# A change to a kernel

A Trainium2 kernel in Tile for eight cores. Each change is traced through the code before it is run; then its result is given, and at the end why.

## The inputs

From the reference program:

~~~python
D_MODEL = 1024
BATCH = 1
SEQ = 256
DEPTH = 4
HEAD_DIM = 64
N_HEADS = D_MODEL // HEAD_DIM
SWA_KV_HEADS = max(1, N_HEADS // 8)
N_MIXERS = 3
SB_BLOCK = 128
MOBA_BLOCK = 256
MOBA_TOPK = 3
MOBA_QCHUNK = 16
SWA_WINDOW = 128
ROPE_THETA = 10000.0
D_FF = -(-8 * D_MODEL // (3 * 256)) * 256
EPS = 1e-6
kernel_name = "hybrid_sb_moba_swa_adaln_trunk"
_drawn_inputs = setup_float32
def setup_float32(seed: int = 0) -> dict:
    key = jax.random.key(0)
    ks = jax.random.split(key, 20)
    d = D_MODEL
    hd = N_HEADS * HEAD_DIM
    n_sb, n_moba, n_swa = (DEPTH + 2) // 3, (DEPTH + 1) // 3, DEPTH // 3
    def nrm(k, shape, scale):
        return jax.random.normal(k, shape, jnp.float32) * scale
    return {
        "x": nrm(ks[0], (BATCH, SEQ, d), 1.0),
        "c": nrm(ks[1], (BATCH, d), 1.0),
        "ada_w": nrm(ks[2], (DEPTH, d, 6 * d), 0.5 * d ** -0.5),
        "ada_b": nrm(ks[3], (DEPTH, 6 * d), 0.02),
        "norm_gain": 1.0 + nrm(ks[4], (DEPTH, 2, d), 0.02),
        "ffn_w_gate": nrm(ks[5], (DEPTH, d, D_FF), d ** -0.5),
        "ffn_w_up": nrm(ks[6], (DEPTH, d, D_FF), d ** -0.5),
        "ffn_w_down": nrm(ks[7], (DEPTH, D_FF, d), D_FF ** -0.5),
        "sb_w_in": nrm(ks[8], (n_sb, d, 3 * hd), d ** -0.5),
        "sb_w_out": nrm(ks[9], (n_sb, hd, d), hd ** -0.5),
        "moba_w_in": nrm(ks[10], (n_moba, d, 3 * hd), d ** -0.5),
        "moba_qk_gain": 1.0 + nrm(ks[11], (n_moba, 2, HEAD_DIM), 0.02),
        "moba_w_out": nrm(ks[12], (n_moba, hd, d), hd ** -0.5),
        "swa_w_in": nrm(ks[13], (n_swa, d, (N_HEADS + 2 * SWA_KV_HEADS) * HEAD_DIM), d ** -0.5),
        "swa_qk_gain": 1.0 + nrm(ks[14], (n_swa, 2, HEAD_DIM), 0.02),
        "swa_sinks": nrm(ks[15], (n_swa, N_HEADS), 0.5),
        "swa_w_out": nrm(ks[16], (n_swa, hd, d), hd ** -0.5),
    }
def setup_float32(seed=0):
    import zlib
    import numpy as np
    out = dict(_drawn_inputs(seed))
    spreads = {}
    factors = {'norm_gain': 4.028, 'moba_qk_gain': 8.0, 'swa_qk_gain': 8.0, 'swa_sinks': 200.0}
    for name, (base, spread) in spreads.items():
        noise = np.random.default_rng([zlib.crc32(name.encode()), seed]).standard_normal(out[name].shape)
        drawn = base * np.exp(spread * noise) if base else spread * noise
        out[name] = __import__('jax').numpy.asarray(drawn.astype(out[name].dtype))
    for name, factor in factors.items():
        out[name] = (out[name] * factor).astype(out[name].dtype)
    return out
def setup_inputs():
    return {k: jnp.asarray(v).astype(jnp.bfloat16) for k, v in setup_float32(0).items()}
~~~

## The kernel

This version passes the check below.

~~~python
import numpy as np
import concourse.bass as bass
from concourse import mybir
F32 = mybir.dt.float32
F16 = mybir.dt.float16
BF = mybir.dt.bfloat16
I32 = mybir.dt.int32
A = mybir.AluOpType
AF = mybir.ActivationFunctionType
ALL = ("core_a", "core_b", "hbm")
RG = [list(range(8))]
L = 4
EPS = 1e-6
NEG = -1e30
KIND = ["sb", "moba", "swa", "sb"]
def input_shard_spec():
    return {
        "ada_w": (None, None, ALL),
        "ada_b": (None, ALL),
        "ffn_w_gate": (None, None, ALL),
        "ffn_w_up": (None, None, ALL),
        "ffn_w_down": (None, ALL, None),
        "sb_w_out": (None, ALL, None),
        "moba_w_out": (None, ALL, None),
        "swa_w_out": (None, ALL, None),
        "swa_sinks": (None, ALL),
    }
def _tables():
    p = np.arange(128)
    ident = np.eye(128, dtype=np.float32)
    blk = np.where((p[:, None] // 64) == np.arange(2)[None, :], 16.0, 0.0).astype(np.float32)
    perm = np.where(p[:, None] == (p[None, :] ^ 32), 1.0, 0.0).astype(np.float32)
    d = p % 64
    inv = (1.0 / (np.float32(10000.0) ** (np.arange(0, 64, 2, dtype=np.float32) / np.float32(64)))).astype(np.float32)
    ang = (np.arange(256, dtype=np.float32)[None, :] * inv[d % 32][:, None]).astype(np.float32)
    cos = np.cos(ang).astype(np.float32)
    sin = (np.sin(ang) * np.where(d < 32, -1.0, 1.0)[:, None]).astype(np.float32)
    first = ident
    second = np.concatenate([perm, cos, sin, blk], 1)
    neg = np.float32(NEG)
    qk_strict = np.where(p[None, :] < p[:, None], 0, neg)
    qk_causal = np.where(p[None, :] <= p[:, None], 0, neg)
    qk_prev = np.where(p[None, :] > p[:, None], 0, neg)
    masks = np.concatenate([qk_strict, qk_prev, qk_causal], 1).astype(np.float32)
    return first, second, masks
def kernel(tc, ins, outs):
    nc = tc.nc
    from contextlib import ExitStack
    with ExitStack() as es:
        Trunk(tc, nc, ins, outs[0], es).run()
ORDER = ""
def op(engine, us, then=0.15, chain=True, need=(), at=()):
    return engine, us, then, chain, (need,) if isinstance(need, str) else need, at
def schedule(streams, fill, marks, order):
    free = {"P": 1.2}
    live = {i: [0.0, g, next(g), []] for i, g in enumerate(streams)}
    def ready(e):
        at = [e[3][k] for k in e[2][5]]
        return max((at or [e[0]]) + [marks[m] for m in e[2][4]])
    def start(e):
        return max(ready(e), free.get(e[2][0], 0.0))
    picks = iter(order)
    while live:
        i = next(picks, None)
        if i is None:
            able = [i for i, e in live.items() if all(m in marks for m in e[2][4])]
            i = min(able, key=lambda i: (start(live[i]), i))
        i = int(i)
        e = live[i]
        engine, us, then, chain, _, _ = e[2]
        idle, t = free.get(engine, 0.0), start(e)
        if engine == "P" and i < 2 and t - idle > FILL_MIN:
            fill(int((t - idle - FILL_SLACK) / FILL_US))
        free[engine] = t + us
        e[3].append(t + us + then)
        if chain:
            e[0] = max(e[0], t + us + then)
        try:
            e[2] = e[1].send(len(e[3]) - 1)
            while isinstance(e[2], str):
                name, _, late = e[2].partition("@")
                marks[name] = e[0] + float(late or 0)
                e[2] = next(e[1])
        except StopIteration:
            del live[i]
FILL_US = 0.135
FILL_MIN = 0.5
FILL_SLACK = 0.3
QUAD = (7.091405209067359, -3.3344031195074244, 4.997372877061841)
CUBE = (10.20238086349761, -4.20187921757607, 7.000817927935437, -6.993052927619673)
class Trunk:
    def __init__(self, tc, nc, ins, out, es):
        self.tc, self.nc, self.ins, self.out, self.es = tc, nc, ins, out, es
        self.const = es.enter_context(tc.sbuf_pool(name="const", bufs=1))
        self.wpool = es.enter_context(tc.sbuf_pool(name="wpool", bufs=1))
        self.adap = es.enter_context(tc.sbuf_pool(name="adap", bufs=2))
        self.workp = es.enter_context(tc.sbuf_pool(name="work", bufs=1))
        self.psum = [es.enter_context(tc.psum_pool(name=f"psum{s}", bufs=4 - s)) for s in range(2)]
        mpool = es.enter_context(tc.psum_pool(name="mpsum", bufs=1))
        self.misc = mpool.tile([128, 256], F32, name="misc")
        self.ada = [None] * L
        self.win = [None] * L
        self.wo = [None] * L
        self.wg = [None] * L
        self.wu = [None] * L
        self.wd = [None] * L
    def ps(self, s, shape, dt, name):
        return self.psum[s].tile(shape, dt, tag=f"ps{s}", name=name)
    def work(self, s, shape, dt, name):
        return self.workp.tile(shape, dt, tag=f"{name}{s}", name=name)
    def c(self, shape, dt, name):
        return self.const.tile(shape, dt, name=name)
    def piece(self, dst, src, hold=True):
        if hold:
            self.nc.gpsimd.memset(dst[(slice(0, 1),) * len(dst.shape)], 0.0)
        self.nc.sync.dma_start(out=dst, in_=src)
    def ada_pieces(self, l, parts=4):
        self.ada[l] = self.adap.tile([128, 8, 768], BF, tag="ada", name=f"ada{l}")
        src = self.ins["ada_w"][l].rearrange("(k p) n -> p k n", p=128)
        n = 8 // parts
        return [(self.ada[l][:, n * i : n * i + n, :], src[:, n * i : n * i + n, :]) for i in range(parts)]
    def qk_pieces(self, l):
        w = self.win[l] = self.wpool.tile([128, 8, 384], BF, name=f"win{l}")
        kind, pid = KIND[l], self.pid
        src = self.ins[kind + "_w_in"][l // 3].rearrange("(k p) n -> p k n", p=128)
        out = [(w[:, :, 0:128], src[:, :, bass.ds(pid * 128, 128)])]
        if kind == "swa":
            out += [(w[:, :, 128 + 64 * h : 192 + 64 * h], src[:, :, bass.ds(self.gid * 64 + 1024, 64)]) for h in range(2)]
        else:
            out.append((w[:, :, 128:256], src[:, :, bass.ds(pid * 128 + 1024, 128)]))
        return out
    def v_pieces(self, l):
        w = self.win[l]
        kind = KIND[l]
        src = self.ins[kind + "_w_in"][l // 3].rearrange("(k p) n -> p k n", p=128)
        if kind == "swa":
            out = [(w[:, :, 256 + 64 * h : 320 + 64 * h], src[:, :, bass.ds(self.gid * 64 + 1152, 64)]) for h in range(2)]
        else:
            out = [(w[:, :, 256:384], src[:, :, bass.ds(self.pid * 128 + 2048, 128)])]
        self.wo[l] = self.wpool.tile([128, 1024], BF, name=f"wo{l}")
        return out + [(self.wo[l][:], self.ins[kind + "_w_out"][l // 3])]
    def up_pieces(self, l):
        out = []
        self.wg[l], self.wu[l], _ = self.ffn_buf[l % 2]
        for t, nm in ((self.wg[l], "ffn_w_gate"), (self.wu[l], "ffn_w_up")):
            src = self.ins[nm][l].rearrange("(k p) n -> p k n", p=128)
            out += [(t[:, 4 * i : 4 * i + 4, 0:352], src[:, 4 * i : 4 * i + 4, :]) for i in range(2)]
        return out
    def down_pieces(self, l):
        t = self.wd[l] = self.ffn_buf[l % 2][2]
        src = self.ins["ffn_w_down"]
        return [(t[:, i, :], src[l, 128 * i : 128 * i + 128, :]) for i in range(2)] + [(t[0:96, 2, :], src[l, 256:352, :])]
    def loader(self):
        def load(pieces, mark, need=()):
            for p in pieces:
                n = p[0].shape[-1]
                us = 128 * p[0].free_size() * 2 / 360e3 * (2 if n <= 128 else 1.06 if n < 512 else 1) + 0.03
                h = yield op("G", 0.06, 1.05, need=need)
                self.piece(*p)
                yield op("Q", us, -1.0, at=(h,))
            yield mark + "@2.0"
        for l in range(L):
            if l:
                yield from load(self.qk_pieces(l), f"qk{l}")
            vs = self.v_pieces(l)
            yield from load(vs[:-1], f"v{l}", () if l else ("first",))
            yield from load(vs[-1:], f"out{l}")
            if l == 0:
                self.nc.gpsimd.dma_start(out=self.masks[:], in_=self.masks_d[:, :])
                h = yield op("G", 0.06, 1.05)
                self.small_loads()
                yield op("Q", 1.0, -1.0, at=(h,))
                yield "small@2.0"
            f = (f"ffn{l - 2}0", f"ffn{l - 2}1") if l > 1 else ()
            yield from load(self.up_pieces(l), f"up{l}", f)
            yield from load(self.down_pieces(l), f"down{l}", f)
            if l + 1 < L:
                if l:
                    yield op("Q", 0.0, 0.0, need=f"mod{l - 1}" if l > 1 else ())
                yield from load(self.ada_pieces(l + 1, 8), f"ada{l + 1}")
    def small_loads(self):
        nc, ins, c = self.nc, self.ins, self.c
        self.second = second = c([128, 642], F32, "second")
        self.piece(second[:], self.second_d[:, :])
        self.perm = second[:, 0:128]
        self.cosT = second[:, 128:384]
        self.sinT = second[:, 384:640]
        self.blk = c([128, 2], F16, "blk")
    def setup(self):
        nc, ins, c = self.nc, self.ins, self.c
        first_np, second_np, masks_np = _tables()
        first_d = nc.inline_tensor(first_np, name="tab_first")
        self.second_d = nc.inline_tensor(second_np, name="tab_second")
        self.masks_d = nc.inline_tensor(masks_np, name="tab_masks")
        c8 = c([8, 128], BF, "c8")
        nc.sync.dma_start(out=c8[:], in_=ins["c"][0].rearrange("(a b) -> a b", a=8))
        ppid = nc.gpsimd.partition_id()
        xin = self.xin = c([32, 1024], BF, "xin")
        for s in range(2):
            nc.gpsimd.dma_start(out=xin[16 * s : 16 * s + 16, :], in_=ins["x"][0, bass.ds(ppid * 16 + 128 * s, 16), :])
        self.ident_t = c([128, 128], F32, "ident")
        ident = self.ident = self.ident_t[:]
        adab = c([24, 128], BF, "adab")
        gain = c([64, 128], BF, "gain")
        ada = iter(self.ada_pieces(0))
        self.piece(*next(ada), hold=False)
        nc.sync.dma_start(out=self.ident_t[:], in_=first_d[:, :])
        self.piece(*next(ada), hold=False)
        nc.sync.dma_start(out=adab[:], in_=ins["ada_b"][:, :].rearrange("l (j p) -> (l j) p", p=128))
        self.piece(*next(ada), hold=False)
        nc.sync.dma_start(out=gain[:], in_=ins["norm_gain"][:, :, :].rearrange("l n (c p) -> (l n c) p", p=128))
        self.piece(*next(ada), hold=False)
        self.pid = nc.sync.partition_id()
        self.gid = self.pid // 4
        qk = self.qk_pieces(0)
        self.piece(*qk[0], hold=False)
        k_dst, k_src = qk[1]
        self.piece(k_dst[:, 0:4, :], k_src[:, 0:4, :], hold=False)
        self.late_k = [(k_dst[:, 4:8, :], k_src[:, 4:8, :])]
        self.warm = c([128, 256], BF, "warm")
        nc.vector.memset(self.warm[:], 1.0)
        ident16 = self.ident16 = c([128, 128], F16, "ident16")
        identb = self.identb = c([128, 128], BF, "identb")
        onesb = self.onesb = c([128, 128], BF, "onesb")
        nc.vector.memset(onesb[:], 1.0 / 1024)
        self.epsm = c([128, 2, 128], BF, "epsm")
        nc.vector.memset(self.epsm[:], 0.0)
        for a, q in enumerate((QUAD, CUBE)):
            left = np.float32(EPS * q[0])
            for row in range(3):
                top = np.float32((left.view(np.uint32) + np.uint32(0x8000) & np.uint32(0xFFFF0000)).view(np.float32))
                nc.vector.memset(self.epsm[32 * row : 32 * row + 1, a, :], float(top))
                left = np.float32(left - top)
        self.ones16 = c([128, 16], BF, "ones16")
        nc.vector.memset(self.ones16[:], 1.0)
        ce = c([8, 128], F32, "ce")
        nc.scalar.activation(ce[:], c8[:], AF.Tanh, scale=0.5)
        nc.vector.tensor_scalar(ce[:], ce[:], 0.5, 0.5, A.mult, A.add)
        nc.vector.tensor_tensor(ce[:], ce[:], c8[:], A.mult)
        pc = self.ps(0, [128, 8], F32, "pc")
        nc.tensor.transpose(pc[:], ce[:], ident[0:8, 0:8])
        cc2 = self.cc2 = c([128, 8, 2], F16, "cc2")
        nc.vector.tensor_copy(cc2[:, :, 0], pc[:])
        nc.vector.tensor_tensor(cc2[:, :, 1], pc[:], cc2[:, :, 0], A.subtract)
        gr = self.gr = c([8, 64], BF, "gr")
        for a, nm in enumerate(("moba_qk_gain", "swa_qk_gain")):
            nc.sync.dma_start(out=gr[4 * a : 4 * a + 2, :], in_=ins[nm][0])
            for u in range(2):
                nc.sync.dma_start(
                    out=gr[4 * a + 2 : 4 * a + 4, 32 * u : 32 * u + 32], in_=ins[nm][0, :, 32 - 32 * u : 64 - 32 * u]
                )
        sinkb = self.sinkb = c([128, 2], BF, "sinkb")
        nc.sync.dma_start(out=sinkb[:], in_=ins["swa_sinks"][:, :].to_broadcast([128, 2]))
        masks = self.masks = c([128, 384], BF, "masks")
        self.zero1 = c([128, 1], F32, "zero1")
        nc.vector.memset(self.zero1[:], 0.0)
        self.sk, self.qz, self.vz = [], [], []
        for s in range(2):
            t = c([128, 2, 128 * (s + 1) + 1], F32, f"sk{s}")
            nc.gpsimd.memset(t[:], 1.0)
            self.sk.append(t)
            t = c([128, 2, 128], F32, f"qz{s}")
            nc.gpsimd.memset(t[:], 0.0)
            self.qz.append(t)
            t = c([128, 2, 192], F16, f"vz{s}")
            nc.gpsimd.memset(t[:], 0.0)
            self.vz.append(t)
        self.kT = c([128, 256], F32, "kT")
        self.ffn_buf = []
        for b in range(2):
            w = [c([128, 8, 384], BF, f"wg{b}"), c([128, 8, 384], BF, f"wu{b}"), c([128, 3, 1024], BF, f"wd{b}")]
            self.ffn_buf.append(w)
            for t in w[:2]:
                nc.gpsimd.memset(t[:, :, 352:384], 0.0)
            nc.gpsimd.memset(w[2][96:128, 2, :], 0.0)
        def two(nm, shape, dt):
            return [c(shape, dt, f"{nm}{s}") for s in range(2)]
        self.hgA = two("hgA", [128, 8, 8, 16], F16)
        self.hgL = two("hgL", [128, 8, 8, 16], F16)
        self.hgF = two("hgF", [128, 8, 8, 16], F16)
        self.rsA = [two(f"rsA{s}", [128, 8, 64], F16) for s in range(2)]
        self.rsF = [two(f"rsF{s}", [128, 8, 64], F16) for s in range(2)]
        self.modall = [c([128, 8, 6], F32, f"mod{l}") for l in range(L)]
        shared = [t[:] for t in (*self.hgA, *self.hgL, *self.hgF, *sum(self.rsA + self.rsF, []), *self.modall)]
        self.cc = self.es.enter_context(self.tc.collective(replica_groups=RG, shared_outs=shared, sems=60))
        self.sem_i = 0
        self.mod = [c([128, 6, 8], F32, f"modl{l}") for l in range(L)]
        self.G = [c([128, 2, 8], F32, f"G{l}") for l in range(L)]
        self.mym = [c([128, 6], F32, f"mym{l}") for l in range(L)]
        nc.vector.tensor_copy(identb[:], ident)
        nc.vector.tensor_copy(ident16[:], ident)
        pt = self.ps(0, [128, 24], BF, "pt")
        nc.tensor.transpose(pt[:], adab[:], identb[0:24, 0:24])
        self.adabT = c([128, 24], F32, "adabT")
        nc.vector.tensor_copy(self.adabT[:], pt[:])
        pm = self.ps(0, [128, 6, 2], F32, "pm")
        self.matvec_rows(pm, 0, range(0, 4))
        self.own_tokens()
        gens, rsts = [], []
        for s in range(2):
            sq = self.work(s, [128, 128], BF, "sq")
            nc.scalar.activation(sq[:], self.xo[s][:], AF.Square, scale=QUAD[0] ** 0.5)
            pms = self.mean_square(s, sq)
            rst = self.work(s, [128, 16], F32, "rst")
            rsts.append((rst, *self.root_tiles(s, 16, "rq")))
            gens.append(self.rsqrt(pms, *rsts[s][1:], QUAD))
        self.matvec_rows(pm, 0, range(4, 6))
        pg = self.ps(1, [128, 64], BF, "pg")
        nc.tensor.transpose(pg[:], gain[:], identb[0:64, 0:64])
        self.gainT = c([128, 64], F32, "gainT")
        self.matvec_rows(pm, 0, range(6, 8))
        for _ in zip(*gens):
            pass
        for g in gens:
            next(g, None)
        nc.vector.tensor_copy(self.gainT[:], pg[:])
        self.mod_send(0, pm, self.late_k[0][0])
        self.xr = []
        for s, (rst, y, _, p) in enumerate(rsts):
            nc.vector.scalar_tensor_tensor(rst[:], p[:], QUAD[2], y[:], A.add, A.mult)
            xr = self.work(s, [128, 8, 16], F32, "xg")
            nc.vector.tensor_tensor(
                xr[:], self.xo[s][:].rearrange("p (c t) -> p c t", c=8),
                rst[:].unsqueeze(1).to_broadcast([128, 8, 16]), A.mult,
            )
            self.xr.append(xr)
        self.mod_finish(0, (0,))
    def first_send(self, s):
        nc = self.nc
        xr = self.xr[s]
        h = yield op("D", 0.2)
        nc.vector.tensor_tensor(xr[:], xr[:], self.bc_t(self.G[0][:, 0, :]), A.mult)
        h16 = self.work(s, [128, 8, 16], F16, "h16")
        sh = self.bc_t(self.modall[0][:].rearrange("p r j -> p (r j)")[:, 0:8])
        h = yield op("D", 0.2)
        nc.vector.tensor_tensor(h16[:], xr[:], sh, A.add)
        yield from self.send(self.hgA[s][:], h16[:], False, at=(h,), repeat="R p c t -> S p R c t")
        if s == 0:
            yield "first"
        l16 = self.work(s, [128, 8, 16], F16, "l16")
        h = yield op("D", 0.2, at=(h,))
        nc.vector.tensor_tensor(xr[:], xr[:], sh, A.add)
        h = yield op("D", 0.2)
        nc.vector.tensor_tensor(l16[:], xr[:], h16[:], A.subtract)
        yield from self.send(self.hgL[s][:], l16[:], repeat="R p c t -> S p R c t")
    def send(self, dst, src, chain=True, us=0.75, at=(), **kw):
        h = yield op("G", 0.35, 0.15, chain, at=at)
        self.exchange(dst, src, **kw)
        return (yield op("Q", us, 0.4, chain, at=(h,)))
    def own_tokens(self):
        nc = self.nc
        self.xo = [self.c([128, 128], F32, f"xo{s}") for s in range(2)]
        pxt = self.ps(0, [128, 8, 32], BF, "pxo")
        for i in range(8):
            nc.tensor.transpose(pxt[:, i, :], self.xin[:, 128 * i : 128 * i + 128], self.identb[0:32, 0:32])
        for s in range(2):
            nc.vector.tensor_copy(
                self.xo[s][:].rearrange("p (c t) -> p c t", c=8), pxt[:, :, 16 * s : 16 * s + 16]
            )
    def rope_setup(self):
        nc = self.nc
        gr2 = self.c([8, 2, 64], BF, "gr2")
        self.rope = {}
        yield op("D", 0.1, 0.1, False, need="small")
        nc.vector.tensor_copy(self.blk[:], self.second[:, 640:642])
        yield op("D", 0.1, need="small")
        nc.vector.tensor_copy(gr2[:], self.gr[:].unsqueeze(1).to_broadcast([8, 2, 64]))
        pgr = self.ps(1, [128, 8], BF, "pgr")
        yield op("P", 0.03, 0.2)
        nc.tensor.transpose(pgr[:], gr2[:].rearrange("p h d -> p (h d)"), self.identb[0:8, 0:8])
        gT = self.c([128, 8], F32, "gT")
        yield op("D", 0.1, 0.2)
        nc.vector.tensor_copy(gT[:], pgr[:])
        self.nsink = self.c([128, 2], F32, "nsink")
        yield op("D", 0.1, 0.2)
        nc.vector.tensor_scalar(self.nsink[:], self.sinkb[:], -1.0, None, A.mult)
        for a, kind in enumerate(("moba", "swa")):
            rc = self.c([128, 2, 256], F32, f"rc{a}")
            rs_ = self.c([128, 2, 256], F32, f"rs{a}")
            for i in range(2):
                sc = 0.125 if i == 0 else 1.0
                yield op("G", 0.45, 0.4, need="small")
                nc.gpsimd.tensor_scalar(rc[:, i, :], self.second[:, 128:384], gT[:, 4 * a + i : 4 * a + i + 1], sc, A.mult, A.mult)
                yield op("G", 0.45, 0.4)
                nc.gpsimd.tensor_scalar(rs_[:, i, :], self.second[:, 384:640], gT[:, 4 * a + 2 + i : 4 * a + 3 + i], sc, A.mult, A.mult)
            self.rope[kind] = (rc, rs_)
    def exchange(self, dst, src, **kw):
        sem = self.cc.sems[self.sem_i]
        self.sem_i += 1
        inc = self.cc.remote_dma_broadcast_einops(dst, src, remote_sem=sem, **kw)
        self.cc.wait_inc(sem, inc, acquire=[dst])
    def mod_matvec(self, l):
        pm = self.ps(0, [128, 6, 2], F32, "pm")
        self.matvec_rows(pm, l, range(8))
        return pm
    def matvec_rows(self, pm, l, rows):
        for k in rows:
            for j in range(6):
                self.nc.tensor.matmul(
                    pm[:, j, :], lhsT=self.ada[l][:, k, 128 * j : 128 * j + 128], rhs=self.cc2[:, k, :],
                    start=k == 0 and j == 0, stop=k == 7, skip_group_check=True,
                )
    def mod_send(self, l, pm, hold=None):
        dst = self.mym[l][:]
        self.nc.vector.tensor_tensor(dst, pm[:, :, 0], self.adabT[:, 6 * l : 6 * l + 6], A.add)
        if hold is not None:
            self.nc.vector.tensor_copy(hold[0:1, 0, 0:1], dst[0:1, 0:1])
            self.nc.sync.dma_start(out=hold, in_=self.late_k[0][1])
        self.nc.vector.tensor_tensor(dst, dst, pm[:, :, 1], A.add)
        self.exchange(self.modall[l][:], dst, repeat="R p j -> S p R j")
    def mod_finish(self, l, parts=(0, 1)):
        nc, mod = self.nc, self.mod[l]
        src = self.modall[l][:].rearrange("p r j -> p (r j)").rearrange("p (v c) -> p v c", c=8)
        for n in range(2):
            if n in parts:
                nc.vector.scalar_tensor_tensor(
                    self.G[l][:, n, :], src[:, 3 * n + 1, :], 1.0,
                    self.gainT[:, 16 * l + 8 * n : 16 * l + 8 * n + 8], A.add, A.mult,
                )
        if 1 in parts:
            nc.vector.tensor_copy(mod[:], src)
            nc.vector.tensor_scalar(mod[:, 5, :], mod[:, 5, :], 0.5, None, A.mult)
    def root_tiles(self, s, n, nm):
        return [self.work(s, [128, n], F32, nm + a) for a in ("y", "r", "p")]
    def rsqrt(self, a, y, r, p, poly):
        nc = self.nc
        yield op("D", 0.08, 0.12)
        nc.vector.tensor_scalar(
            y[:].bitcast(I32), a.bitcast(I32), -0.5, float(0x5F3759DF - (1 << 31 if len(poly) == 4 else 0)), A.mult, A.add
        )
        yield op("D", 0.08, 0.12)
        nc.vector.tensor_tensor(r[:], y[:], y[:], A.mult)
        yield op("D", 0.08, 0.12)
        nc.vector.tensor_tensor(r[:], r[:], a, A.mult)
        for i, b in enumerate(poly[1:-1]):
            yield op("D", 0.08, 0.12)
            nc.vector.scalar_tensor_tensor(p[:], p[:] if i else r[:], b, r[:], A.add, A.mult)
    def mean_square(self, s, sq):
        pms = self.ps(s, [128, 16], F32, "pms")[:]
        self.add_eps(pms, 0)
        for i in range(8):
            self.nc.tensor.matmul(
                pms, lhsT=self.onesb[:], rhs=sq[:, 16 * i : 16 * i + 16], start=False, stop=i == 7, skip_group_check=True
            )
        return pms
    def add_eps(self, dst, a):
        self.nc.tensor.matmul(
            dst, lhsT=self.epsm[:, a, :], rhs=self.ones16[:, 0 : dst.shape[-1]], start=True, stop=False, skip_group_check=True
        )
    def bc_t(self, ap8):
        return ap8.unsqueeze(2).to_broadcast([128, 8, 16])
    def norm_send(self, l, n, s, dst, squares, mark=None):
        nc = self.nc
        x3 = self.xo[s][:].rearrange("p (c t) -> p c t", c=8)
        sq, hs = squares
        xg = self.work(s, [128, 8, 16], F32, "xg")
        hg = yield op("G", 0.36, 0.12, False, f"mod{l}" if l and n == 0 else ())
        nc.gpsimd.tensor_tensor(xg[:], x3, self.bc_t(self.G[l][:, n, :]), A.mult)
        yield op("P", 0.25, 0.2, at=hs)
        pms = self.mean_square(s, sq)
        y, r, p = self.root_tiles(s, 16, "rq")
        for i, o in enumerate(self.rsqrt(pms, y, r, p, QUAD)):
            h = yield o
            if i == 0:
                hy = h
            if i == 1:
                hg = yield op("G", 0.36, 0.14, False, at=(hy, hg))
                nc.gpsimd.tensor_tensor(xg[:], xg[:], y[:].unsqueeze(1).to_broadcast([128, 8, 16]), A.mult)
        yield op("D", 0.2, at=(h, hg))
        nc.vector.scalar_tensor_tensor(xg[:], p[:].unsqueeze(1).to_broadcast([128, 8, 16]), QUAD[2], xg[:], A.add, A.mult)
        h16 = self.work(s, [128, 8, 16], F16, "h16")
        yield op("D", 0.2)
        nc.vector.tensor_tensor(h16[:], xg[:], self.bc_t(self.mod[l][:, 3 * n, :]), A.add)
        if mark:
            yield mark
        yield from self.send(dst[:], h16[:], repeat="R p c t -> S p R c t")
    def residual(self, l, n, s, rs, hq):
        nc = self.nc
        x, t = self.xo[s], self.work(s, [128, 128], F32, "rt")
        sq = self.work(s, [128, 128], BF, "sq")
        hs = []
        for b in range(2):
            pr = self.ps(s, [128, 64], F32, f"pr")
            f = slice(64 * b, 64 * b + 64)
            h = yield op("P", 0.27, 0.2, at=(hq[b],))
            for r in range(8):
                nc.tensor.matmul(pr[:], lhsT=self.ident16[:], rhs=rs[b][:, r, :], start=r == 0, stop=r == 7, skip_group_check=True)
            h = yield op("D", 0.14, 0.13, at=(h,))
            nc.vector.tensor_tensor(
                t[:, f].rearrange("p (c t) -> p c t", c=4), pr[:].rearrange("p (c t) -> p c t", c=4),
                self.mod[l][:, 3 * n + 2, 4 * b : 4 * b + 4].unsqueeze(2).to_broadcast([128, 4, 16]), A.mult,
            )
            h = yield op("D", 0.14, 0.15, at=(h,))
            nc.vector.tensor_tensor(x[:, f], x[:, f], t[:, f], A.add)
            if n == 1 and l + 1 == L:
                yield from self.store(s, b, h)
            else:
                hs.append((yield op("A", 0.14, 0.16, False, at=(h,))))
                nc.scalar.activation(sq[:, f], x[:, f], AF.Square, scale=QUAD[0] ** 0.5)
        return sq, tuple(hs)
    def store(self, s, b, at):
        nc = self.nc
        pf = self.ps(s, [16, 512], F32, "pf")
        h = yield op("P", 0.3, 0.2, False, at=(at,))
        for i in range(4):
            j = 4 * b + i
            nc.tensor.transpose(pf[:, 128 * i : 128 * i + 128], self.xo[s][:, 16 * j : 16 * j + 16], self.ident)
        o16 = self.work(s, [16, 512], BF, f"ob{b}")
        h = yield op("A", 0.48, 0.15, False, at=(h,))
        nc.scalar.copy(o16[:], pf[:])
        dst = self.rsA[s][b][:].rearrange("p r f -> p (r f)").bitcast(BF)
        yield from self.send(dst, o16[:], at=(h,), us=0.38, repeat="R p f -> S (R p) f")
        nc.sync.dma_start(out=self.out[0, 128 * s : 128 * s + 128, 512 * b : 512 * b + 512], in_=dst)
    def send_partial(self, s, mms, dst, mark):
        nc = self.nc
        y16 = [self.work(s, [128, 8, 4, 16], F16, f"y16{b}") for b in range(2)]
        py = [self.ps(s, [128, 4, 128], F32, "py") for _ in range(2)]
        n = len(mms)
        hp, hq = {}, []
        for k, (mm, at) in enumerate(mms):
            for b in range(2):
                hp[b] = yield op("P", 0.28, 0.2, False, at=at)
                for i in range(4):
                    mm(4 * b + i, py[b][:, i, :], k == 0 and i == 0, k == n - 1)
        for b in range(2):
            o = y16[b][:].rearrange("p S c t -> p c S t")
            i_ = py[b][:].rearrange("p c (S t) -> p c S t", S=8)
            h = yield op("A", 0.48, 0.1, b == 1, at=(hp[b],))
            nc.scalar.copy(o, i_)
            if b:
                yield mark
            src = y16[b][:].rearrange("p S c t -> p S (c t)")
            hq.append((yield from self.send(dst[b][:], src, b == 1, 0.38, (h,), rearrange="R p S f -> S p R f")))
        return hq
    def project(self, l, s, i, hs, dst, hk=None):
        n = 8 * len(hs)
        h = yield op(
            "P", 0.068 * n, 0.2 if i else 0.0, i < 2, (f"qk{l}",) if i < 2 else (f"v{l}",), at=() if i < 2 else (hk,)
        )
        for m in range(n):
            self.nc.tensor.matmul(
                dst, lhsT=self.win[l][:, m % 8, 128 * i : 128 * i + 128], rhs=hs[m // 8][:, :, m % 8, :],
                start=m == 0, stop=m == n - 1,
            )
        return h
    def q_k(self, l, s):
        hs = [self.hgA[s]] if l else [self.hgA[s], self.hgL[s]]
        pq = self.ps(s, [128, 2, 128], F32, "pq")
        yield from self.project(l, s, 0, hs, pq[:, 0, :])
        hk = yield from self.project(l, s, 1, hs, pq[:, 1, :])
        return pq, hk
    def v_(self, l, s, hk):
        pqv = self.ps(s, [128, 128], F32, "pqv")
        hv = yield from self.project(l, s, 2, [self.hgA[s]], pqv[:], hk)
        return pqv, hv
    def put_v(self, pqv, s, hv):
        nc = self.nc
        v16 = self.work(s, [128, 128], F16, "v16")
        h = yield op("A", 0.16, 0.18, False, at=(hv,))
        nc.scalar.copy(v16[:], pqv[:])
        pv = self.ps(s, [128, 128], F16, "pv")
        h = yield op("P", 0.07, 0.2, False, at=(h,))
        nc.tensor.transpose(pv[:], v16[:], self.ident16[:])
        h = yield op("A", 0.16, 0.18, False, at=(h,))
        nc.scalar.copy(self.vz[s][:, :, 0:64], pv[:].rearrange("p (h d) -> p h d", h=2))
        return h
    def weigh_values(self, l, s, p16, diag, at, hv):
        nc = self.nc
        nb = s + 1
        a16 = self.work(s, [128, 2, nb, 128], F16, "a16")
        ha = []
        for h in range(2):
            pa = self.ps(s, [128, nb, 128], F32, "pa")
            t = yield op("P", 0.1 * nb, 0.2, False, at=at[h])
            for b in range(nb):
                nc.tensor.matmul(pa[:, b, :], lhsT=p16[:, h, 128 * b : 128 * b + 128], rhs=diag[h], start=True, stop=True)
            ha.append((yield op("A", 0.16 if s == 0 else 0.26, 0.17, at=(t,))))
            nc.scalar.copy(a16[:, h, :, :], pa[:])
        po = self.ps(s, [128, 128], F32, "po")
        terms = [(b, h) for h in range(2) for b in range(nb)]
        yield op("P", 0.13 * nb, 0.2, need=(f"v{l}0", f"out{l}"), at=(*ha, hv))
        for i, (b, h) in enumerate(terms):
            v = self.vz[b][:].rearrange("p a b -> p (a b)")[:, 128 * h : 128 * h + 128]
            nc.tensor.matmul(po[:], lhsT=v, rhs=a16[:, h, b, :], start=i == 0, stop=i == len(terms) - 1)
        o16 = self.work(s, [128, 128], F16, "o16")
        t = yield op("A", 0.16, 0.17)
        nc.scalar.copy(o16[:], po[:])
        def mm(c, dst, start, stop):
            nc.tensor.matmul(dst, lhsT=self.wo[l][:, 128 * c : 128 * c + 128], rhs=o16[:], start=start, stop=stop, skip_group_check=True)
        return (yield from self.send_partial(s, [(mm, (t,))], self.rsA[s], f"wo{l}{s}"))
    def scores(self, l, s, hq, hk, band):
        nc, qz, kT = self.nc, self.qz[s], self.kT
        nk = 128 * (s + 1)
        pz, hz = [], []
        if s == 0:
            yield f"kv{l}"
        m0, m1 = band
        for h in range(2):
            z = self.ps(s, [128, nk], F32, "pz")
            hz.append((yield op("P", 0.35 if s == 0 else 0.6, 0.2, False, need=f"kv{l}" if s else (), at=(hq[h], hk))))
            nc.tensor.matmul(z[:], lhsT=qz[:, h, :], rhs=kT[:, 0:nk], start=True, stop=False, skip_group_check=True)
            nc.tensor.matmul(z[:, nk - (m1 - m0) : nk], lhsT=self.identb[:], rhs=self.masks[:, m0:m1], start=False, stop=True, skip_group_check=True)
            pz.append(z)
        return pz, hz
    def attn_sb(self, l, s):
        nc, qz, kT = self.nc, self.qz[s], self.kT
        pq, hk = yield from self.q_k(l, s)
        if l:
            pqv, hv = yield from self.v_(l, s, hk)
        hkt = yield op("D", 0.2, 0.15, at=(hk,))
        nc.vector.tensor_copy(kT[:, 128 * s : 128 * s + 128], pq[:, 1, :])
        hq = []
        for h in range(2):
            hq.append((yield op("A", 0.16, 0.17, False, at=(hk,))))
            nc.scalar.mul(qz[64 * h : 64 * h + 64, h, :], pq[64 * h : 64 * h + 64, 0, :], 0.125)
        nk = 128 * (s + 1)
        pz, hz = yield from self.scores(l, s, hq, hkt, (0, 128))
        if l == 0:
            pqv, hv = yield from self.v_(l, s, hk)
        keep = self.work(s, [128, 2, nk], F32, "e")
        p16 = self.work(s, [128, 2, nk], F16, "p16")
        sk = self.sk[s]
        hh = []
        for h in range(2):
            hh.append((yield op("A", 0.17 if s == 0 else 0.27, 0.15, at=(hz[h],))))
            nc.scalar.activation(keep[:, h, :], pz[h][:], AF.Tanh, scale=0.5)
        hv = yield from self.put_v(pqv, s, hv)
        yield f"v{l}{s}"
        for h in range(2):
            hh[h] = yield op("D", 0.14 if s == 0 else 0.2, 0.13, at=(hh[h],))
            nc.vector.tensor_scalar(keep[:, h, :], keep[:, h, :], -0.5, 0.5, A.mult, A.add)
        for h in range(2):
            hh[h] = yield op("D", 0.33 if s == 0 else 0.6, 0.13, at=(hh[h],))
            nc.vector.tensor_tensor_scan(
                sk[:, h, 0:nk][:, ::-1], keep[:, h, :][:, ::-1], self.zero1[:].to_broadcast([128, nk]),
                1.0, A.mult, A.add,
            )
            if h == 0:
                hh[0] = yield op("G", 0.36 if s == 0 else 0.68, 0.18, at=(hh[0],))
                nc.gpsimd.tensor_tensor(p16[:, 0, :], sk[:, 0, 1 : nk + 1], sk[:, 0, 0:nk], A.subtract)
        hh[1] = yield op("D", 0.2 if s == 0 else 0.33, 0.15, at=(hh[1],))
        nc.vector.tensor_tensor(p16[:, 1, :], sk[:, 1, 1 : nk + 1], sk[:, 1, 0:nk], A.subtract)
        return (yield from self.weigh_values(l, s, p16, [self.ident16[:]] * 2, [(hh[0],), (hh[1],)], hv))
    def attn_soft(self, l, s):
        nc, qz, kT = self.nc, self.qz[s], self.kT
        swa = KIND[l] == "swa"
        tk = slice(128 * s, 128 * s + 128)
        pq, hk = yield from self.q_k(l, s)
        pqv, hv = yield from self.v_(l, s, hk)
        sq2 = self.work(s, [128, 2, 128], F16, "sq2")
        t = yield op("A", 0.26, 0.17, need="rope", at=(hk,))
        nc.scalar.activation(sq2[:], pq[:], AF.Square, scale=CUBE[0] ** 0.5 / 32)
        raw = self.work(s, [128, 2, 128], F32, "raw")
        hr = yield op("A", 0.26, 0.17, False, at=(hk,))
        nc.scalar.copy(raw[:], pq[:])
        pss = self.ps(s, [128, 4], F32, "pss")[:]
        yield op("P", 0.2, 0.2, at=(t,))
        self.add_eps(pss, 1)
        for i in range(2):
            nc.tensor.matmul(pss[:, 2 * i : 2 * i + 2], lhsT=sq2[:, i, :], rhs=self.blk[:], start=False, stop=True, skip_group_check=True)
        ropec, ropes = self.rope[KIND[l]]
        t1 = self.work(s, [128, 2, 128], F32, "t1")
        ht1 = yield op("G", 0.68, 0.13, False, at=(hr,))
        nc.gpsimd.tensor_tensor(t1[:], raw[:], ropec[:, :, tk], A.mult)
        prm = self.ps(s, [128, 2, 128], F32, "prm")
        hm = yield op("P", 0.53, 0.2, False, at=(hr,))
        nc.tensor.matmul(prm[:], lhsT=self.perm, rhs=raw[:], start=True, stop=True)
        t2 = self.work(s, [128, 2, 128], F32, "t2")
        rq = self.work(s, [128, 2], F32, "rq2")
        rk = self.work(s, [128, 2, 64], F32, "rk")
        y, r, p = self.root_tiles(s, 4, "r4")
        for i, o in enumerate(self.rsqrt(pss, y, r, p, CUBE)):
            hp = yield o
            if i == 2:
                ht2 = yield op("D", 0.33, 0.13, False, at=(hm,))
                nc.vector.tensor_tensor(t2[:], prm[:], ropes[:, :, tk], A.mult)
            if i == 3:
                ht1 = yield op("G", 0.41, 0.13, False, at=(ht1, ht2))
                nc.gpsimd.tensor_tensor(t1[:, 1, :], t1[:, 1, :], t2[:, 1, :], A.add)
        t = yield op("D", 0.2, 0.15, at=(hp,))
        nc.vector.scalar_tensor_tensor(
            rk[:], p[:, 2:4].unsqueeze(2).to_broadcast([128, 2, 64]), CUBE[3],
            y[:, 2:4].unsqueeze(2).to_broadcast([128, 2, 64]), A.add, A.mult,
        )
        hq = []
        for h in range(2):
            hp_ = slice(64 * h, 64 * h + 64)
            hq.append((yield op("D", 0.2, 0.15, False, at=(ht2, ht1))))
            nc.vector.tensor_tensor(qz[hp_, h, :], t1[hp_, 0, :], t2[hp_, 0, :], A.add)
        hv = yield from self.put_v(pqv, s, hv)
        yield f"v{l}{s}"
        prk = self.ps(s, [128, 128], F32, "prk")
        t = yield op("P", 0.27, 0.2, at=(t,))
        nc.tensor.matmul(prk[:], lhsT=rk[:].rearrange("p h d -> p (h d)"), rhs=self.ident, start=True, stop=True)
        hkt = yield op("D", 0.2, 0.16, at=(t, ht1))
        nc.vector.tensor_tensor(kT[:, tk], t1[:, 1, :], prk[:], A.mult)
        yield op("D", 0.08, 0.12, False, at=(hp,))
        nc.vector.scalar_tensor_tensor(rq[:], p[:, 0:2], CUBE[3], y[:, 0:2], A.add, A.mult)
        nk = 128 * (s + 1)
        pz, hz = yield from self.scores(l, s, hq, hkt, (128, 384) if s == 1 and swa else (256, 384))
        m = self.work(s, [128, 2], F32, "m")
        nm = self.work(s, [128, 2], F32, "nm")
        e = self.work(s, [128, 2, nk], F16, "p16")
        sm = self.work(s, [128, 2], F32, "sm")
        for h in range(2):
            c = slice(h, h + 1)
            t = yield op("D", 0.2 if s == 0 else 0.33, 0.13, at=(hz[h],))
            nc.vector.tensor_reduce(m[:, c], pz[h][:], mybir.AxisListType.X, A.max)
            t = yield op("D", 0.08, 0.14, at=(t,))
            nc.vector.scalar_tensor_tensor(nm[:, c], m[:, c], -1.0, rq[:, c], A.mult, A.mult)
            if swa:
                t = yield op("D", 0.08, 0.14, at=(t,))
                nc.vector.tensor_tensor(nm[:, c], nm[:, c], self.nsink[:, c], A.min)
            hn = t
            t = yield op("A", 0.44 if s == 0 else 0.54, 0.12, at=(t,))
            nc.scalar.activation(e[:, h, :], pz[h][:], AF.Exp, scale=rq[:, c], bias=nm[:, c], accum_out=sm[:, c])
        if swa:
            es_ = self.work(s, [128, 2], F32, "es")
            h = yield op("D", 0.08, 0.14, False, at=(hn,))
            nc.vector.tensor_tensor(es_[:], nm[:], self.nsink[:], A.subtract)
            h = yield op("A", 0.1, 0.12, False, at=(h,))
            nc.scalar.activation(es_[:], es_[:], AF.Exp)
            t = yield op("D", 0.08, 0.13, at=(h, t))
            nc.vector.tensor_tensor(sm[:], sm[:], es_[:], A.add)
        t = yield op("D", 0.08, 0.13, at=(t,))
        nc.vector.reciprocal(sm[:], sm[:])
        dg = self.work(s, [128, 2, 128], F16, "dg")
        h0 = yield op("D", 0.16, 0.15, at=(t,))
        nc.vector.tensor_scalar(dg[:, 0, :], self.ident16[:], sm[:, 0:1], None, A.mult)
        h1 = yield op("A", 0.18, 0.18, at=(t,))
        nc.scalar.mul(dg[:, 1, :], self.ident16[:], sm[:, 1:2])
        return (yield from self.weigh_values(l, s, e, [dg[:, 0, :], dg[:, 1, :]], [(h0,), (h1,)], hv))
    def ffn(self, l, s):
        nc, h = self.nc, self.hgF[s]
        pgu = [self.ps(s, [128, 2, 128], F32, "pgu") for _ in range(3)]
        act = self.work(s, [128, 384], F16, "act")
        e = self.work(s, [128, 384], F32, "fe")
        ha = []
        for i in range(3):
            f = slice(128 * i, 128 * i + 128)
            pg, pu = (pgu[i][:, u, :] for u in range(2))
            yield op("P", 0.55, 0.0, need=(f"up{l}", f"down{l}"))
            for j in range(8):
                nc.tensor.matmul(pg, lhsT=self.wg[l][:, j, f], rhs=h[:, :, j, :], start=j == 0, stop=j == 7, skip_group_check=True)
            t = yield op("P", 0.55, 0.2, False)
            for j in range(8):
                nc.tensor.matmul(pu, lhsT=self.wu[l][:, j, f], rhs=h[:, :, j, :], start=j == 0, stop=j == 7, skip_group_check=True)
            ha.append(t)
        for i in range(3):
            f = slice(128 * i, 128 * i + 128)
            pg, pu = (pgu[i][:, u, :] for u in range(2))
            t = yield op("A", 0.16, 0.15, False, at=(ha[i],))
            nc.scalar.activation(e[:, f], pg, AF.Tanh, scale=0.5)
            t = yield op("D", 0.2, 0.13, False, at=(t,))
            nc.vector.scalar_tensor_tensor(e[:, f], e[:, f], 1.0, pg, A.add, A.mult)
            ha[i] = yield op("D", 0.2, 0.16, False, at=(t,))
            nc.vector.tensor_tensor(act[:, f], e[:, f], pu, A.mult)
        def mm(k):
            def one(c, dst, start, stop):
                nc.tensor.matmul(
                    dst, lhsT=self.wd[l][:, k, 128 * c : 128 * c + 128], rhs=act[:, 128 * k : 128 * k + 128],
                    start=start, stop=stop, skip_group_check=True,
                )
            return one
        return (yield from self.send_partial(s, [(mm(k), (ha[k],)) for k in range(3)], self.rsF[s], f"ffn{l}{s}"))
    def modulation(self):
        yield op("D", 0.5, need="v0")
        self.mod_finish(0, (1,))
        yield from self.rope_setup()
        yield "rope"
        for l in range(1, L):
            yield op("P", 1.25, 0.2, need=(f"hF{l - 1}", f"ada{l}"))
            pm = self.mod_matvec(l)
            yield op("D", 0.3, 0.15)
            self.mod_send(l, pm)
            yield op("Q", 0.1)
            yield op("D", 0.4, need=f"ffn{l - 1}0")
            self.mod_finish(l)
            yield f"mod{l}"
    def stream(self, s):
        squares = None
        for l in range(L):
            yield from (self.norm_send(l, 0, s, self.hgA[s], squares) if l else self.first_send(s))
            hq = yield from (self.attn_sb(l, s) if KIND[l] == "sb" else self.attn_soft(l, s))
            squares = yield from self.residual(l, 0, s, self.rsA[s], hq)
            yield from self.norm_send(l, 1, s, self.hgF[s], squares, None if s else f"hF{l}")
            hq = yield from self.ffn(l, s)
            squares = yield from self.residual(l, 1, s, self.rsF[s], hq)
    def run(self):
        E = mybir.EngineType
        with self.tc.manual_schedule(engines={E.PE, E.Activation, E.DVE, E.Pool, E.SP}):
            self.setup()
            schedule([self.stream(0), self.stream(1), self.modulation(), self.loader()], self.fill, {"qk0": 1.6}, ORDER)
    def fill(self, n):
        for _ in range(n):
            self.nc.tensor.matmul(
                self.misc[:], lhsT=self.warm[:, 0:128], rhs=self.warm[:], start=True, stop=True, skip_group_check=True
            )
~~~

## The check

Each version is built for the chip and then run in the instruction-level simulator with its race detector on. The run must end, and the outputs must be finite and agree with the reference within bounds. A version can fail by a data race, a semaphore race, a deadlock, NaN or inf, wrong values, a read of memory that it has not written, or a refusal by the build. The simulator fills memory that was never written with NaN and refuses most reads of bytes that still belong to an earlier tile. Tile gives a tile its slot at its first write; tiles of one tag take their slots in the order in which the code first writes them, while other ready work may be reordered; a deadlock over slots is found when the kernel is built.

## Change 1, to the kernel above

~~~diff
--- before.py
+++ after.py
@@ -334,15 +334,9 @@
         sh = self.bc_t(self.modall[0][:].rearrange("p r j -> p (r j)")[:, 0:8])
         h = yield op("D", 0.2)
         nc.vector.tensor_tensor(h16[:], xr[:], sh, A.add)
-        yield from self.send(self.hgA[s][:], h16[:], False, at=(h,), repeat="R p c t -> S p R c t")
+        yield from self.send(self.hgA[s][:], h16[:], at=(h,), repeat="R p c t -> S p R c t")
         if s == 0:
             yield "first"
-        l16 = self.work(s, [128, 8, 16], F16, "l16")
-        h = yield op("D", 0.2, at=(h,))
-        nc.vector.tensor_tensor(xr[:], xr[:], sh, A.add)
-        h = yield op("D", 0.2)
-        nc.vector.tensor_tensor(l16[:], xr[:], h16[:], A.subtract)
-        yield from self.send(self.hgL[s][:], l16[:], repeat="R p c t -> S p R c t")
     def send(self, dst, src, chain=True, us=0.75, at=(), **kw):
         h = yield op("G", 0.35, 0.15, chain, at=at)
         self.exchange(dst, src, **kw)
@@ -544,7 +538,7 @@
             )
         return h
     def q_k(self, l, s):
-        hs = [self.hgA[s]] if l else [self.hgA[s], self.hgL[s]]
+        hs = [self.hgA[s]]
         pq = self.ps(s, [128, 2, 128], F32, "pq")
         yield from self.project(l, s, 0, hs, pq[:, 0, :])
         hk = yield from self.project(l, s, 1, hs, pq[:, 1, :])
~~~

### Trace

**Step 1. Hunks.**
- `first_send`: `send(self.hgA[s][:], h16[:], False, ...)` drops the `False`, so `chain` takes its default `True`. The tile `l16` (tag `l16{s}`), two DVE ops, one in-place rewrite of `xr` and the broadcast into `hgL[s]` with its semaphore are deleted.
- `q_k`: `hs` is `[self.hgA[s]]` in every layer. PSUM `pq[:, 0, :]` and `pq[:, 1, :]` of layer 0 are now summed over 8 products instead of 16. `hgL` stays allocated and stays in `shared`.

**Step 2. The accumulation group.** `n = 8 * len(hs)` is 8 for layer 0. Trip m=0 has `start=True`, `win[0][:, 0, 0:128]` against `hgA[s][:, :, 0, :]`. Trip m=4 reads chunk 4, and m=7 has `stop=m == n - 1`. For i=1 the same eight run into columns 128–255 of the bank. The second `start` clears the written-bits of the whole bank, but the q group has already issued all eight, and the Trainium skill's PSUM page says that only bits are cleared, not data. The q values survive, and k begins by overwriting. Each index `hs[m // 8]` is `hs[0]`; none runs past the list.

**Step 3. Does any reader of `hgL` remain?** Its printed uses are the allocation, `shared`, the deleted send and the deleted list entry. `v_` passes `[self.hgA[s]]`. No read of unwritten bytes arises. What the collective does with a shared tile that is never written is not printed.

**Step 4. Semaphores.** `exchange` takes `self.cc.sems[self.sem_i]` and increments the index. Before the change: 4 modulation sends, 4 in `first_send`, 6 + 8 in `norm_send`, 16 for attention partials, 16 for FFN partials and 4 stores, 58 of 60. Now there are 56. Each exchange still owns a fresh semaphore, with its own `wait_inc(sem, inc, acquire=[dst])`. The removed wait covered `hgL` alone; the wait on `hgA` remains for the matmuls that read `hgA`.

**Step 5. Could peers overwrite `hgA` too early without the second exchange?** The next write to `hgA[s]` is layer 1's `norm_send`. It needs this stream's `residual`, whose `rsF` blocks come from all eight cores. A core sends those after its own layer-0 attention and FFN; its attention output depends on q, k and v computed from `hgA`. For s=0 and s=1 alike the dependency chain orders the reads before the overwrite.

**Step 6. Slots and the scheduler.** `xr` was made with tag `xg{s}`; its last reader is now the add into `h16`. The next `xg` and `h16` are first written in layer 0's second norm, after attention, so the old tiles can be released. Handles index `e[3]`, and `at=(h,)` still names the `h16` add. `chain=True` only alters the model times that order the emission. `yield "first"` still follows the s=0 send, so the loader's `need` is met. No cyclic wait is visible.

**Step 7. What was the second term worth?** Deleted: `xr = xr + sh`, then `l16 = xr - h16`, the rounding remainder of the float16 `h16`. With it, `W·hgA + W·hgL` gave nearly float32 q and k. Now q and k see h rounded to 11 significant bits, relative error around 1.5e-4 rms.

`norm_gain` is scaled by 4.028, so entries of h are about 4. With `w_in` at scale `d ** -0.5`, q and k are about 4 each. A score sums 64 products of size 16 and takes 0.125: about 16 in spread. Two rounded factors give a score error near 16 · 2e-4 ≈ 3e-3. Stick-breaking turns that into a few parts in a thousand on weights, larger after a product over many keys.

**Step 8. Do later layers damp or magnify it?** The attention result enters x through the gate, so x may shift by roughly 1e-3 relative. Layers 1 and 2 have qk gains of 8 on both sides: scores of order 64. A relative shift of 1e-3 becomes about 0.06–0.1 in a score, several percent of a softmax weight wherever two keys compete. That enters layer 2, again with gain 64, and can reach order one on contested rows. Layers 1–3 already use float16 h alone, but a disturbance in layer 0 passes both sharp softmaxes. The `epsm` split into three bfloat16 pieces shows similar care. The check's numeric bound is not printed, so this is a likelihood.

**Step 9. Weighing.** Ordering, slots, counts and operands close in steps 2 to 6. The remaining danger is step 7's lost remainder magnified as in step 8. The forecast is finite outputs that drift beyond the bound, with a fair chance that the bound is loose enough.

Verdict before the run: it gives wrong values (chance of passing: 35 in 100).

### Result

The version read memory that it had not written, or went out of bounds.

~~~text
concourse.bass_interp.WorkerFailure: Worker process crashed during simulation: 1 (exit code 1), 2 (exit code 1), 4 (exit code 1), 5 (exit code 1), 6 (exit code 1), 7 (exit code 1), 8 (exit code 1)
Worker 1 raised RuntimeError: Attempt to read data for sbuf tensor masks_175 (id: 23) accessed memory that's uninitialized
(The other workers' errors are in this exception's `raised`, and on stderr.)
~~~

## Trying a fix

The message says that a read of SBUF tensor `masks` met bytes never written. Its only writer is the `gpsimd.dma_start` in `loader`, emitted after the v and out pieces of layer 0; its only reader is the second matmul of `scores`. A read is ordered only behind writes emitted earlier, and `schedule` picks by modelled start. For s=0 `scores` names no mark, for s=1 only `kv{l}`. The deleted `l16` ops and send, and the shorter `hs` (16 to 8 products, 1.09 to 0.54 per projection), let `scores` be picked before that load. The repair must put the load first: `small` is yielded after it, so `scores` needs `small`; restoring the old delays would only hide this. `residual` likewise reads `mod[0]` without a mark for `mod_finish(0, (1,))`; it gets `mod0`.

~~~diff
--- before.py
+++ after.py
@@ -480,5 +480,5 @@
             for r in range(8):
                 nc.tensor.matmul(pr[:], lhsT=self.ident16[:], rhs=rs[b][:, r, :], start=r == 0, stop=r == 7, skip_group_check=True)
-            h = yield op("D", 0.14, 0.13, at=(h,))
+            h = yield op("D", 0.14, 0.13, need=f"mod{l}", at=(h,))
             nc.vector.tensor_tensor(
                 t[:, f].rearrange("p (c t) -> p c t", c=4), pr[:].rearrange("p (c t) -> p c t", c=4),
@@ -592,5 +592,5 @@
         for h in range(2):
             z = self.ps(s, [128, nk], F32, "pz")
-            hz.append((yield op("P", 0.35 if s == 0 else 0.6, 0.2, False, need=f"kv{l}" if s else (), at=(hq[h], hk))))
+            hz.append((yield op("P", 0.35 if s == 0 else 0.6, 0.2, False, need=("small", f"kv{l}") if s else "small", at=(hq[h], hk))))
             nc.tensor.matmul(z[:], lhsT=qz[:, h, :], rhs=kT[:, 0:nk], start=True, stop=False, skip_group_check=True)
             nc.tensor.matmul(z[:, nk - (m1 - m0) : nk], lhsT=self.identb[:], rhs=self.masks[:, m0:m1], start=False, stop=True, skip_group_check=True)
@@ -761,4 +761,5 @@
         yield op("D", 0.5, need="v0")
         self.mod_finish(0, (1,))
+        yield "mod0"
         yield from self.rope_setup()
         yield "rope"
~~~

With `small` needed, every mask matmul is emitted after the load and waits for its data. The loader reaches `small` needing only `first`, and `mod0` needs only `v0`, so the host scheduler cannot lock. The order around `pgr` and the `ps1` slots shifts, but the live tiles there are freed by Activation reads that wait for no later matmul. The larger risk is numeric: layer 0 keeps the rounded q and k, which the crash hid, and the bound is not printed. Chance of passing: 62 in 100.

The patched version passed the check.

The run confirms that with `need` on `small` the fault is gone and the values agree without the `hgL` term; the patched version was not run on a chip. The patch cures it, but `small` also covers the `second` load and 2.0 of modelled time, where a mark right after the masks line would do. The `mod0` hunk is not proven alone. "freed by Activation reads" is incomplete: `vector.tensor_copy` also reads `pq`.

## Why change 1 failed

A read that no `need`, in its own `op` or in an earlier one that must precede it, puts behind the load is ordered by modelled times alone: dependency tracking sees only writes already emitted. Before the change a margin in those times, about 5.85 for the masks line against 7.16 for the first score op, was the only protection. By hand count it becomes 5.106 against 4.576. A chip would be harmed: the code orders no load before that read, so leftover bytes would be added to the scores.

The trace in hindsight. Step 6 went wrong. It noted that "`chain=True` only alters the model times that order the emission" and closed there, assuming that emission order carries no correctness. It checked `need` for `"first"` but never asked which reads have no `need` at all. No step visited `self.masks`. Step 3's "No read of unwritten bytes arises" holds for `hgL` only; for the kernel as a whole it is false. Step 9 carried the error on: ordering had not closed in steps 2 to 6, and the lost remainder of step 7 was not the only danger left.

The tries name the deleted send and the shorter projections, but a third printed fact belongs with them: `marks[name] = e[0] + float(late or 0)` moves `"first"` from 0.75 to 2.4 once the send is chained, and the loader's v pieces wait for that mark.

Step 8 and the forecast in step 9 were also too pessimistic about the remainder that step 7 estimates: the patched version still lacks the `hgL` term and agrees with the reference, so the lost remainder stays within bounds for these inputs. The 58 and 56 exchanges of step 4 recount correctly.

To carry over. Where a Python scheduler emits instructions by modelled time, a change to durations, chaining or marks calls for checking each read of a late-loaded tile: either a mark yielded after the load is needed by the read's `op`, or by an earlier one that must precede it, or the emission times must be recounted.
